# A change to a kernel

A Trainium2 kernel in raw Bass. Each change is traced through the code before it is run; then its result is given, and at the end why.

## The inputs

From the reference program:

~~~python
D_MODEL = 1024
BATCH = 1
SEQ = 1024
DEPTH = 2
DEC_BATCH = 8
DEC_SEQ = 4
PAST_LEN = 256
PAGE_SIZE = 128
N_A_LAYERS = DEPTH // 2
N_B_LAYERS = DEPTH - N_A_LAYERS
N_HEADS = 16
HEAD_DIM = D_MODEL // N_HEADS
CONV_WIDTH = 31
D_FF = 256 * math.ceil(8 * D_MODEL / (3 * 256))
Q_BLOCK = 128
LOGIT_BIAS_INIT = -6.0
RMS_EPS = 1e-6
LN_EPS = 1e-5
kernel_name = 'yoco_conformer_conv_stick_breaking_step'
_drawn_inputs = setup_inputs
def setup_inputs(seed: int = 0) -> dict:
    key = jax.random.key(seed)
    ks = jax.random.split(key, 32)
    f32 = jnp.float32
    n_pages = PAST_LEN // PAGE_SIZE
    n_used = DEC_BATCH * n_pages
    n_phys = n_used + max(1, n_used // 4)
    hd = N_HEADS * HEAD_DIM
    def nrm(k, shape, scale=1.0):
        return jax.random.normal(k, shape, f32) * scale
    page_table = jax.random.permutation(ks[5], n_phys)[:n_used].reshape(DEC_BATCH, n_pages).astype(jnp.int32)
    return {
        'x_prompt': nrm(ks[0], (BATCH, SEQ, D_MODEL)),
        'x_sample': nrm(ks[1], (DEC_BATCH, DEC_SEQ, D_MODEL)),
        'state_conv': nrm(ks[2], (N_A_LAYERS, DEC_BATCH, CONV_WIDTH - 1, D_MODEL), 0.5),
        'cache_k': nrm(ks[3], (n_phys, PAGE_SIZE, N_HEADS, HEAD_DIM)),
        'cache_v': nrm(ks[4], (n_phys, PAGE_SIZE, N_HEADS, HEAD_DIM)),
        'page_table': page_table,
        'norm_mix': 1.0 + nrm(ks[6], (DEPTH, D_MODEL), 0.02),
        'norm_ffn': 1.0 + nrm(ks[7], (DEPTH, D_MODEL), 0.02),
        'conv_w_pw1': nrm(ks[8], (N_A_LAYERS, D_MODEL, 2 * D_MODEL), D_MODEL ** -0.5),
        'conv_b_pw1': nrm(ks[9], (N_A_LAYERS, 2 * D_MODEL), 0.02),
        'conv_w_dw': nrm(ks[10], (N_A_LAYERS, CONV_WIDTH, D_MODEL), CONV_WIDTH ** -0.5),
        'conv_b_dw': nrm(ks[11], (N_A_LAYERS, D_MODEL), 0.02),
        'conv_ln_g': 1.0 + nrm(ks[12], (N_A_LAYERS, D_MODEL), 0.02),
        'conv_ln_b': nrm(ks[13], (N_A_LAYERS, D_MODEL), 0.02),
        'conv_w_pw2': nrm(ks[14], (N_A_LAYERS, D_MODEL, D_MODEL), D_MODEL ** -0.5),
        'conv_b_pw2': nrm(ks[15], (N_A_LAYERS, D_MODEL), 0.02),
        'kv_norm': 1.0 + nrm(ks[16], (D_MODEL,), 0.02),
        'w_kv': nrm(ks[17], (D_MODEL, 2 * hd), D_MODEL ** -0.5),
        'w_q': nrm(ks[18], (N_B_LAYERS, D_MODEL, hd), 0.5 * D_MODEL ** -0.5),
        'w_o': nrm(ks[19], (N_B_LAYERS, hd, D_MODEL), hd ** -0.5),
        'b_logit': LOGIT_BIAS_INIT + nrm(ks[24], (N_B_LAYERS, N_HEADS), 0.5),
        'ffn_w_gate': nrm(ks[20], (DEPTH, D_MODEL, D_FF), D_MODEL ** -0.5),
        'ffn_w_up': nrm(ks[21], (DEPTH, D_MODEL, D_FF), D_MODEL ** -0.5),
        'ffn_w_down': nrm(ks[22], (DEPTH, D_FF, D_MODEL), D_FF ** -0.5),
        'final_norm': 1.0 + nrm(ks[23], (D_MODEL,), 0.02),
    }
def setup_inputs(seed=0):
    import zlib
    import numpy as np
    out = dict(_drawn_inputs(seed))
    spreads = {}
    factors = {'cache_k': 3.433,
     'norm_ffn': 3.001,
     'conv_ln_g': 3.802,
     'conv_ln_b': 4.125,
     'kv_norm': 8.21,
     'w_q': 2.948,
     'final_norm': 8.446,
     'conv_b_pw2': 4.222}
    for name, (base, spread) in spreads.items():
        noise = np.random.default_rng([zlib.crc32(name.encode()), seed]).standard_normal(out[name].shape)
        drawn = base * np.exp(spread * noise) if base else spread * noise
        out[name] = __import__('jax').numpy.asarray(drawn.astype(out[name].dtype))
    for name, factor in factors.items():
        out[name] = (out[name] * factor).astype(out[name].dtype)
    return out
~~~

## The kernel

This version passes the check below. Parts that the changes do not touch are left out, as marked.

~~~python
from contextlib import ExitStack
import numpy as np
import concourse.bass as bass
from concourse import mybir
F32 = mybir.dt.float32
F32R = mybir.dt.float32r
I32 = mybir.dt.int32
ALU = mybir.AluOpType
ACT = mybir.ActivationFunctionType
ds = bass.ds
P = 128
D = 1024
KC = D // P
SEQ = 1024
NB, NQ = 8, 4
NS = NB * NQ
T = SEQ + NS
NTG = 3
TG = T // NTG
PT2 = SEQ - 2 * TG
# ... lines 21 to 23 left out
W = 31
PAD = W - 1
PE_TAPS = 7
LATE_PE_TAPS = (8, 16)
LOOP_CHUNKS = KC - 2
CONV_OPS = 2 * (W - PE_TAPS)
def pe_taps(c):
    return LATE_PE_TAPS[c - LOOP_CHUNKS] if isinstance(c, int) and c >= LOOP_CHUNKS else PE_TAPS
def conv_ops_before(c):
    late = range(LOOP_CHUNKS, c) if isinstance(c, int) else ()
    return c * CONV_OPS - 2 * sum(pe_taps(i) - PE_TAPS for i in late)
SLOT = PAD + NQ
RMS_EPS, LN_EPS = 1e-6, 1e-5
RAW, RING = 2, 4
# ... lines 38 to 44 stand in the diff
LN_EXP_SET = 6
PARAMS = [("g_mix0", 8), ("g_ffn0", 8), ("g_kv", 8), ("g_mix1", 8), ("g_ffn1", 8), ("g_final", 8),
          ("b_pw1", 16), ("b_dw", 8), ("ln_g", 8), ("ln_b", 8), ("b_pw2", 8), ("w_dw", 8 * W)]
NPAR = sum(n for _, n in PARAMS)
U_PW1 = 0
U_PW2 = U_PW1 + 16
U_FFN0 = U_PW2 + 8
U_K = U_FFN0 + 3 * FC
U_V = U_K + 8
U_Q = U_V + 8
U_O = U_Q + 8
U_O2 = U_O + 8
U_FFN1 = U_O2 + 8
UNITS = U_FFN1 + 3 * FC
UNITS_CONV = U_PW2
# ... lines 60 to 67 left out
REST_TILE = {3: 0, 5: 1, 1: 2, 4: 0, 6: 1, 7: 2}
SMALL_REST = {0: 0, 2: P + 1}
REST_FREE = {0: -2, 1: -7, 2: -2, 3: 0, 4: 1, 5: 4, 7: 4}
OUT_CHUNK = {NCHUNK + 3: 0, PAIR - 1: 1}
class Segment:
    def __init__(self, qb, low, n, off):
        self.qb, self.low, self.n = qb, low, n
        self.off = off
        self.cols = slice(off, off + n * P)
        self.first, self.last = low + n == qb + 1, low == 0
def chunk(g):
    off, out = 0, []
    for qb, low, n in HEAD_CHUNKS[g % NCHUNK]:
        out.append(Segment(qb, low, n, off))
        off += n * P
    assert off == QT
# ... lines 84 to 89 left out
PAIR_FIRST, FOUR_FIRST = layer_jobs(2), layer_jobs(4)
# ... lines 91 to 98 left out
def tiles_until(jobs, u, tg=NTG - 1):
# ... lines 100 to 103 left out
def wait_count(eng, semaphore, count):
    if count > 0:
        eng.wait_ge(semaphore, count)
PASSED = [None]
def build(nc, x_t, params, wstream, conv_state, cache_kt, cache_v, page_table, bias_row, bias_dec,
# ... lines 109 to 112 left out
    def sb(name, shape, dt=F32, stack=None):
# ... lines 114 to 121 left out
    par = sb("par", [P, NPAR])
# ... lines 123 to 130 left out
    sq = sb("sq", [P, 2, TG])
    lnv = sb("lnv", [P, TG])
    xg = sb("xg", [P, 3, TG])
    q_dec = sb("q_dec", [P, KC, NB, 2 * NQ])
    with ExitStack() as r:
        cv = sb("cv", [P, KC, T], F32, r)
        us = sb("us", [P, KC, NB, SLOT], F32, r)
        ub = sb("ub", [P, PAD + SEQ], F32, r)
    with ExitStack() as r:
        hh = sb("hh", [P, 4, T], F32R, r)
        hl = sb("hl", [P, 4, T], F32R, r)
        sg = sb("sg", [P, 2, TG], F32, r)
    with ExitStack() as r:
        stage = sb("stage", [P, 2, T], F32, r)
        stage_h = sb("stage_h", [P, 2, SEQ], F32R, r)
        stage_l = sb("stage_l", [P, 2, SEQ], F32R, r)
        vn = sb("vn", [P, 6, QT], F32, r)
    with ExitStack() as r:
        s_sb = sb("s_sb", [P, NZ, QT], F32, r)
        at_sb = sb("at_sb", [P, AT_TILES, QT], F32, r)
        q1_sb = [sb("q1h_sb", [P, SEQ], F32R, r), sb("q1l_sb", [P, SEQ], F32R, r)]
        mask_r = sb("mask_r", [P, P], F32R, r)
        sb("gap", [P, 448], F32, r)
        k_sb = sb("k_sb", [P, 2, SEQ], F32R, r)
        v_sb = sb("v_sb", [P, SEQ // P, 3 * DH], F32, r)
        q0_sb = [sb("q0h_sb", [P, SEQ], F32R, r), sb("q0l_sb", [P, SEQ], F32R, r)]
# ... lines 157 to 159 left out
    with ExitStack() as r:
        kp = sb("kp", [P, 4, KC, P], F32, r)
        vp = sb("vp", [P, 4, D], F32, r)
        kn = sb("kn", [P, KC, NS], F32, r)
        vnew = sb("vnew", [NS, D], F32, r)
        b_dec = sb("b_dec", [1, QT], F32, r)
        one_row = sb("one_row", [1, P], F32, r)
        pages = sb("pages", [1, 2 * NB], I32, r)
        ds_sb = sb("ds_sb", [P, 3, QT], F32, r)
    da_sb = ds_sb
    q_sb = [q0_sb, q1_sb]
    rest_tiles = [ssq[:], xg[:].rearrange("p a t -> p (a t)"), rstd[:]]
    small_rest = sq[:].rearrange("p a t -> p (a t)")
    mask_src = small_rest[:, 2 * TG - P:2 * TG]
    def rest(seg, first, n):
        if seg.qb in SMALL_REST:
            tile, base = small_rest, SMALL_REST[seg.qb]
        else:
            tile, base = rest_tiles[REST_TILE[seg.qb]], SEQ - (seg.qb + 1) * P
        return tile[:, base + first:base + first + n]
    ubs = [ub, ssq]
    diag_memory = (xg[:].rearrange("p a t -> p (a t)"), rstd)
    def diag(k):
        return diag_memory[k // 8][:, k % 8 * P:(k % 8 + 1) * P]
    banks = [ctx.enter_context(nc.psum_tensor(f"bank{i}", [P, 512], F32)) for i in range(8)]
    A, B, DN = banks[0:3], banks[3:6], banks[6:8]
    Z, TB = banks[0:NZ], banks[NZ:6]
    off = {}
    o = 0
    for name, n in PARAMS:
        off[name] = o
        o += n
    def pcol(name, c):
        if isinstance(c, int):
            return par[:, off[name] + c:off[name] + c + 1]
        return par[:, ds(c + off[name], 1)]
    def tgs(tg):
        return slice(tg * TG, (tg + 1) * TG)
    w_in = [sem(f"w_in{i}") for i in range(RAW)]
    w_hi = sem("w_hi")
    w_split = sem("w_split")
    w_done = sem("w_done")
    x_in = [sem(f"x_in{tg}") for tg in range(NTG)]
# ... lines 203 to 206 left out
    class Norm:
        def __init__(self, name):
# ... lines 209 to 211 left out
            self.ln = sem(name + "_ln")
# ... lines 213 to 215 left out
            self.ready = sem(name + "_ready")
    n_mix0, n_ffn0, n_kv, n_ffn1, n_fin = (Norm(n) for n in ("mix0", "ffn0", "kv", "ffn1", "fin"))
    class Requant:
        def __init__(self, name):
            self.rstd = None
            self.xg, self.hi, self.ready = sem(name + "_xg"), sem(name + "_hi"), sem(name + "_ready")
    n_mix1 = Requant("mix1")
    class Glu:
        done = sem("glu_done")
# ... lines 225 to 227 left out
        taps = sem("conv_taps")
        init = sem("conv_init")
        conv = sem("conv_step")
        saved = [sem("conv_saved0"), sem("conv_saved1")]
        dec_saved = sem("conv_dec_saved")
        dec = sem("conv_dec")
        mean = sem("ln_mean")
        cen = sem("ln_cen")
        sq = sem("ln_sq")
        sqr = sem("ln_sqr")
        ln = sem("ln_ln")
# ... lines 239 to 242 left out
        ready = sem("ln_ready")
    class Lin:
        done = sem("lin_done")
# ... lines 246 to 248 left out
    l_pw2, l_k, l_v, l_q, l_o = (Lin(i) for i in range(5))
# ... lines 250 to 258 left out
    class Ffn:
# ... lines 260 to 265 left out
        add = sem("ffn_add")
# ... lines 267 to 270 left out
    class Att:
# ... lines 272 to 280 left out
        keep = sem("z_keep")
# ... lines 282 to 288 left out
    class Dec:
# ... lines 290 to 298 left out
        ln = sem("dec_ln")
# ... lines 300 to 310 left out
    def _(sp):
# ... lines 312 to 314 left out
        def load_units(first, last):
            with sp.Fori(0, (last - first) // 4) as it:
                for s in range(4):
                    u = it * 4 + (first + s)
                    wait_alone(sp, w_split, u + 1)
                    sp.dma_start(w_raw[:, (first + s) % RAW], wstream[ds(u, 1)].rearrange("a p n -> (a p) n"))\
                      .then_inc(w_in[(first + s) % RAW], 16)
# ... lines 322 to 351 left out
        sp.dma_start(kn[:], k_t[:, SEQ:T].rearrange("(c p) t -> p c t", p=P)).then_inc(Dec.new_in, 16)
        sp.dma_start(vnew[:], v_nat[SEQ:T, :]).then_inc(Dec.new_in, 16)
        sp.dma_start(b_dec[:], bias_dec).then_inc(Dec.new_in, 16)
        sp.wait_ge(Dec.page_in, 16)
        def load_page(n, ring, cache, done, landed):
            page = sp.value_load(pages[0:1, n:n + 1], min_val=0, max_val=cache_v.shape[0] - 1)
            sp.wait_ge(done, n + 1)
# ... lines 359 to 368 left out
        for j, (u, tg) in enumerate(OUT_JOBS):
# ... lines 370 to 372 left out
            for n in DEC_SCORES.get(j, ()):
                if n + 4 < 2 * NB:
                    load_keys(n + 4)
            for n in DEC_VALUES.get(j, ()):
                if n + 4 < 2 * NB:
# ... lines 378 to 383 left out
    def _(pool):
# ... lines 385 to 392 left out
        pool.affine_select(out=ident[:], in_=ident[:], compare_op=ALU.not_equal, fill=1.0, base=0,
                           pattern=[[-1, P]], channel_multiplier=1).then_inc(consts, 1)
        pool.affine_select(out=neg_tri[:], in_=neg_tri[:], compare_op=ALU.is_ge, fill=0.0, base=0,
                           pattern=[[-1, P]], channel_multiplier=1).then_inc(consts, 1)
        pool.memset(ub[:, 0:PAD], 0.0).then_inc(consts, 1)
        def split_unit(u):
            wait_alone(pool, w_in[u % RAW], (u // RAW + 1) * 16)
            wait_alone(pool, w_done, u + 2)
            pool.tensor_copy(wh[:, u % RING], w_raw[:, u % RAW]).then_inc(w_hi, 1)
            pool.wait_ge(w_hi, u + 1)
            pool.tensor_tensor(wl[:, u % RING], w_raw[:, u % RAW], wh[:, u % RING].bitcast(F32), ALU.subtract)\
                .then_inc(w_split, 1)
        def split_units(first, last):
            with pool.Fori(0, (last - first) // 4) as it:
                for s in range(4):
                    u = it * 4 + (first + s)
                    q, r = divmod(first + s, RAW)
                    pool.wait_ge(w_in[r], (it * (4 // RAW) + (q + 1)) * 16)
                    wait_alone(pool, w_done, u + 2)
                    slot = (first + s) % RING
                    pool.tensor_copy(wh[:, slot], w_raw[:, r]).then_inc(w_hi, 1)
                    pool.wait_ge(w_hi, u + 1)
                    pool.tensor_tensor(wl[:, slot], w_raw[:, r], wh[:, slot].bitcast(F32), ALU.subtract)\
                        .then_inc(w_split, 1)
# ... lines 417 to 442 stand in the diff
        pool.memset(mask_src, MASKED).then_inc(Att.mask_src, 1)
        pool.wait_ge(Att.mask_src, 1)
        pool.affine_select(out=mask_src, in_=mask_src, compare_op=ALU.is_ge, fill=0.0, base=0,
                           pattern=[[1, P]], channel_multiplier=-1).then_inc(Att.mask_src, 1)
        for n in range(2):
            pool.wait_ge(k_stored[n], 5 * 16 * (KC // 2))
        for n in range(6):
            pool.wait_ge(v_stored[n], 16 * (3 * KC // 6))
        pool.memset(v_sb[:, :, DH:2 * DH], 0.0).then_inc(Att.v_zero, 1)
        def att_weights(g):
            pool.wait_ge(Att.sig, g + 1)
            pool.wait_ge(Att.rest, g + 1)
            for seg in chunk(g):
                tile = s_sb[:, g % NZ, seg.cols]
                ins = pool.tensor_tensor(tile, rest(seg, seg.low * P + 1, seg.n * P), tile, ALU.mult)
# ... lines 458 to 462 left out
        def dec_mask(done, tile):
            v = tile.rearrange("p (c b e q) -> p c b e q", c=KC, b=NB, e=2)
            for n, (base, pat, mul) in enumerate((
                    (0, [[-NQ, NB], [0, 2], [0, NQ]], 1),
                    (-1, [[NQ, NB], [0, 2], [1, NQ]], -1))):
                for c in range(KC):
                    if n:
                        pool.wait_ge(done, c + 1)
                    pool.affine_select(out=v[:, c], in_=v[:, c], compare_op=ALU.is_ge, fill=0.0, base=base,
                                       pattern=pat, channel_multiplier=mul).then_inc(done, 1)
# ... lines 473 to 475 left out
        dec_mask(Dec.s_mask, ds_sb[0:NS, 2, :])
        split_unit(U_O + 6)
        pool.wait_ge(Dec.a, 1)
        dec_mask(Dec.a_mask, da_sb[0:NS, 2, :])
# ... lines 480 to 483 left out
    def _(act):
# ... lines 485 to 487 left out
        for tg in range(NTG):
            act.dma_start(x[:, :, tgs(tg)], x_t[:, tgs(tg)].rearrange("(c p) t -> p c t", p=P)).then_inc(x_in[tg], 16)
        act.dma_start(par[:], params).then_inc(par_in, 16)
        act.dma_start(us[:], conv_state).then_inc(us_in, 16)
        act.sem_inc(Glu.saved[0], 16)
        act.sem_inc(Glu.saved[1], 16)
# ... lines 494 to 497 left out
        def inv_rms(n, tg, bank):
# ... lines 499 to 501 left out
            act.activation(lnv[:], bank[:, 0:TG], ACT.Ln, bias=eps[:, 0:1]).then_inc(n.ln, 1)
            act.wait_ge(n.ln, tg + 1)
            act.activation(rstd[:, tgs(tg)], lnv[:], ACT.Exp, scale=-0.5).then_inc(n.rstd, 1)
        def split_norm(n, tg):
            for c in range(KC):
                j = tg * KC + c
                act.wait_ge(n.xg, j + 1)
                act.activation(xh[:, c, tgs(tg)], xg[:, j % 3], ACT.Copy).then_inc(n.hi, 1)
# ... lines 510 to 516 left out
        for tg in range(NTG):
            act.wait_ge(x_in[tg], 16)
            for c in range(KC):
                square(n_mix0, tg * KC + c, x[:, c, tgs(tg)])
        norm(n_mix0, lambda tg: A[tg])
        act.wait_ge(par_in, 16)
        act.wait_ge(n_mix0.ready, NTG * KC)
        def conv_chunk(it, u):
            c = it * 2 + u
            taps = pe_taps(c)
            wait_alone(act, Glu.taps, c + 1)
            for k in range(taps):
                mm = act.activation(diag(k), ident[:], ACT.Copy, scale=pcol("w_dw", c * W + (W - taps + k)))
            mm.then_inc(Glu.diag, 1)
            for tg in range(NTG):
                j = it * (2 * NTG) + (u * NTG + tg)
                act.wait_ge(Glu.done, j + 1)
                wait_alone(act, Glu.out, j + 3)
                act.activation(sq[:, tg % 2], B[tg][:, 0:TG], ACT.Sigmoid, bias=pcol("b_pw1", c + KC))\
                   .then_inc(Glu.sig, 1)
            wait_alone(act, Glu.out, it * (2 * NTG) + (u * NTG + 3 + NTG))
            act.dma_start(u_tail[ds(c, 1)].rearrange("a p n -> (a p) n"), ubs[u][:, SEQ:SEQ + PAD])\
               .then_inc(Glu.saved[u], 16)
            wait_alone(act, Glu.taps, c + 2)
            for h in range(2):
                ins = act.activation(cv[:, ds(c, 1), h * QT:(h + 1) * QT].rearrange("p a t -> p (a t)"), DN[h][:],
                                     ACT.Identity, bias=pcol("b_dw", c))
# ... lines 544 to 549 left out
        act.dma_start(us_tail, us[:]).then_inc(Glu.dec_saved, 16)
        def ln_squares(tg):
            for c in range(KC):
                j = tg * KC + c
                act.wait_ge(Glu.cen, j + 1)
                act.wait_ge(Glu.sqr, j + 1)
                act.activation(sq[:, j % 2], cv[:, c, tgs(tg)], ACT.Square).then_inc(Glu.sq, 1)
        def ln_tail(tg):
            table(LN_EXP_SET)
            act.wait_ge(Glu.sqr, 2 + (tg + 1) * KC)
            if tg:
                act.wait_ge(Glu.rstd, tg)
            act.activation(lnv[:], DN[tg % 2][:, 0:TG], ACT.Ln, bias=eps[:, 1:2]).then_inc(Glu.ln, 1)
            act.wait_ge(Glu.ln, tg + 1)
            act.activation(rstd[:, tgs(tg)], lnv[:], ACT.Exp, scale=-0.5).then_inc(Glu.rstd, 1)
            for c in range(KC):
                j = tg * KC + c
                act.wait_ge(Glu.y, j + 1)
                if j >= 3:
                    act.wait_ge(Glu.ready, j - 2)
                act.activation(xg[:, j % 3], cv[:, c, tgs(tg)], ACT.Silu, bias=pcol("ln_b", c),
# ... lines 571 to 582 stand in the diff
                square(n, j, x[:, u, tgs(tg)])
        residual_squares(l_pw2, n_ffn0)
        norm(n_ffn0, lambda tg: DN[tg % 2])
        def ffn(f, n_next):
            def tile(it, jj, cc, parity, tg):
                j = it * 6 + (f.hidden + jj)
                act.wait_ge(f.up, j + 1)
                act.wait_ge(f.mul, j + 2)
                act.activation(sg[:, jj % 2], A[jj % 3][:, 0:TG], ACT.Silu).then_inc(f.silu, 1)
                act.wait_ge(f.mul, j + 4)
                act.activation(hh[:, 2 * parity + cc, tgs(tg)], B[jj % 3][:, 0:TG], ACT.Copy).then_inc(f.hi, 1)
            def group(it, parity, jobs=GROUP_JOBS):
                for jj, (cc, tg) in enumerate(jobs):
                    tile(it, jj, cc, parity, tg)
# ... lines 597 to 602 left out
            for tg in range(NTG):
                for c in range(KC):
                    j = tg * KC + c
                    act.wait_ge(f.add, f.outs + 2 + 24 * (NG - 1) + j + 1)
                    square(n_next, j, x[:, c, tgs(tg)])
        act.wait_ge(Glu.dec_saved, 16)
        for n in range(2):
            act.wait_ge(Glu.saved[n], 16 * (KC // 2 + 1))
        ffn(f0, n_kv)
        norm(n_kv, lambda tg: B[tg])
        def project_out(l, out, scr, stored, scale):
            base = 0 if l is l_k else NTG * KC
            per_chunk = (4 + (out is not None)) * 16
            def store(c):
                act.wait_ge(l.out, l.base + 6 + tiles_until(PAIR_FIRST, c))
                act.wait_ge(kq_lo, base + tiles_until(PAIR_FIRST, c))
                if out is not None:
                    act.dma_start(out[c * P:(c + 1) * P, :], stage[:, c % 2]).then_inc(stored[c % 2], 16)
                for e in range(2):
                    for i, part in enumerate((stage_h, stage_l)):
                        act.dma_start(scr[2 * c + e, i], part[DH * e:DH * (e + 1), c % 2].bitcast(F32))\
                           .then_inc(stored[c % 2], 16)
            for j, (c, tg) in enumerate(PAIR_FIRST):
                if c >= 2 and tg == 0:
                    act.wait_ge(stored[c % 2], per_chunk * (c // 2))
                    if out is None:
                        act.wait_ge(q_bd, 2 * (c - 1))
                n = TG if tg < NTG - 1 else PT2
                act.wait_ge(l.done, l.base + j + 1)
                act.activation(stage[:, c % 2, tgs(tg)], banks[j % 6][:, 0:TG], ACT.Copy, scale=scale)
                act.activation(stage_h[:, c % 2, tg * TG:tg * TG + n], banks[j % 6][:, 0:n], ACT.Copy, scale=scale)\
# ... lines 634 to 648 left out
        for j, (c, tg) in enumerate(PAIR_LAST):
# ... lines 650 to 653 left out
            act.wait_ge(l_v.done, l_v.base + j + 1)
            act.activation(stage[:, c % 2, tgs(tg)], banks[j % 6][:, 0:TG], ACT.Copy).then_inc(l_v.out, 1)
            if tg == NTG - 1 and 0 < c < KC - 1:
                store_values(c - 1)
        for tg in range(NTG):
# ... lines 659 to 663 left out
        def att_sigmoids(g):
# ... lines 665 to 667 left out
            act.activation(s_sb[:, g % NZ], Z[g % NZ][:], ACT.Sigmoid, bias=b_sb[:, h:h + 1]).then_inc(Att.sig, 1)
            act.activation(Z[g % NZ][:], Z[g % NZ][:], ACT.Sigmoid, bias=nb_sb[:, h:h + 1], scale=-1.0)\
               .then_inc(Att.keep, 1)
# ... lines 671 to 674 left out
        def att_out(g):
            it, qt = g // PAIR, OUT_CHUNK[g % PAIR]
            act.wait_ge(Att.av, g + 1)
            act.activation(xh[:, it, qt * QT:(qt + 1) * QT], DN[qt][:], ACT.Copy).then_inc(Att.o_hi, 1)
# ... lines 679 to 687 left out
        def dec_softplus():
            for n, (i, rows) in enumerate(((2, NS), (1, P), (0, P))):
# ... lines 690 to 692 left out
                act.activation(ds_sb[0:rows, i], ds_sb[0:rows, i], ACT.Ln, bias=1.0).then_inc(Dec.ln, 1)
# ... lines 694 to 697 left out
        def dec_out():
            act.wait_ge(Dec.pv, 4 + 2 * NB + KC)
# ... lines 700 to 704 left out
        for j, (u, tg) in enumerate(OUT_JOBS):
            act.wait_ge(l_o.out, l_o.base + j + 7)
# ... lines 707 to 720 left out
        for tg in range(NTG):
            inv_rms(n_fin, tg, B[tg])
        for tg in range(NTG):
            for c in range(KC):
                act.wait_ge(n_fin.xg, tg * KC + c + 1)
                act.dma_start(y_t[c * P:(c + 1) * P, tgs(tg)], x[:, c, tgs(tg)]).then_inc(y_out, 16)
        act.wait_ge(y_out, 16 * NTG * KC)
    @block.vector
    def _(v):
# ... lines 730 to 734 left out
        v.sem_inc(Ffn.add, 2)
        v.sem_inc(Ffn.lo, 3)
        def clear_ssq(n):
            v.memset(ssq[:], 0.0).then_inc(n.ssq, 2)
        def add_square(n, tg, jj, base=0):
            v.wait_ge(n.sq, base + (jj + 1))
            v.wait_ge(n.ssq, base + (jj + 2))
            v.tensor_tensor(ssq[:, tgs(tg)], ssq[:, tgs(tg)], sq[:, jj % 2], ALU.add).then_inc(n.ssq, 1)
        def normalise(n, g_name, tg):
            if n.rstd is not None:
                v.wait_ge(n.rstd, tg + 1)
            for c in range(KC + 1):
                j = tg * KC + c
                if c < KC:
                    if j >= 3:
                        v.wait_ge(n.ready, j - 2)
                    v.scalar_tensor_tensor(out=xg[:, j % 3], in0=x[:, c, tgs(tg)], scalar=pcol(g_name, c),
                                           in1=rstd[:, tgs(tg)], op0=ALU.mult, op1=ALU.mult).then_inc(n.xg, 1)
                if c:
                    v.wait_ge(n.hi, j)
                    v.tensor_tensor(xl[:, c - 1, tgs(tg)], xg[:, (j - 1) % 3],
                                    xh[:, c - 1, tgs(tg)].bitcast(F32), ALU.subtract).then_inc(n.ready, 1)
        clear_ssq(n_mix0)
        for tg in range(NTG):
# ... lines 759 to 761 left out
        for tg in range(NTG):
# ... lines 763 to 767 left out
        def glu_rows(half, u):
            c = half * 2 + u
            for tg in range(NTG):
                v.wait_ge(Glu.sig, c * NTG + (tg + 1))
                if tg == 0:
                    v.wait_ge(Glu.saved[u], half * 16 + 16)
                    v.wait_ge(Glu.conv, c * CONV_OPS + CONV_OPS)
                n = TG if tg < NTG - 1 else PT2
                ins = v.scalar_tensor_tensor(out=ubs[u][:, PAD + tg * TG:PAD + tg * TG + n], in0=A[tg][:, 0:n],
                                             scalar=pcol("b_pw1", c), in1=sq[:, tg % 2, 0:n],
                                             op0=ALU.add, op1=ALU.mult)
                if tg == NTG - 1:
                    row = us[:, c, :, PAD:SLOT] if isinstance(c, int) else \
                        us[:, ds(c, 1), :, PAD:SLOT].rearrange("p a b q -> p (a b) q")
                    ins = v.scalar_tensor_tensor(
                        out=row, in0=A[tg][:, PT2:TG].rearrange("p (b q) -> p b q", q=NQ), scalar=pcol("b_pw1", c),
                        in1=sq[:, tg % 2, PT2:TG].rearrange("p (b q) -> p b q", q=NQ), op0=ALU.add, op1=ALU.mult)
                ins.then_inc(Glu.out, 1)
        def conv(half, u):
            c = half * 2 + u
            v.wait_ge(Glu.init, c + 1)
            done = conv_ops_before(c) + 2 * CONV_OPS
            for k in range(W - pe_taps(c)):
                tap = par[:, off["w_dw"] + c * W + k:off["w_dw"] + c * W + k + 1] if isinstance(c, int) else \
                    par[:, ds(c * W + (off["w_dw"] + k), 1)]
                for h in range(2):
                    out = cv[:, c, h * QT:(h + 1) * QT] if isinstance(c, int) else \
                        cv[:, ds(c, 1), h * QT:(h + 1) * QT].rearrange("p a t -> p (a t)")
                    if k:
                        v.wait_ge(Glu.conv, done + (2 * k + h - 1))
                    v.scalar_tensor_tensor(out=out, in0=ubs[u][:, h * QT + k:h * QT + k + QT], scalar=tap, in1=out,
                                           op0=ALU.mult, op1=ALU.add).then_inc(Glu.conv, 1)
# ... lines 800 to 808 left out
        def ln_centre(tg):
            v.wait_ge(Glu.mean, tg + 1)
            for c in range(KC):
                v.tensor_tensor(cv[:, c, tgs(tg)], cv[:, c, tgs(tg)], A[tg][:, 0:TG], ALU.subtract)\
                 .then_inc(Glu.cen, 1)
        def ln_scale(tg):
            v.wait_ge(Glu.rstd, tg + 1)
            for c in range(KC + 1):
                j = tg * KC + c
                if c < KC:
                    v.tensor_tensor(cv[:, c, tgs(tg)], cv[:, c, tgs(tg)], rstd[:, tgs(tg)], ALU.mult)\
                     .then_inc(Glu.y, 1)
                if c:
                    v.wait_ge(Glu.hi, j)
                    v.tensor_tensor(xl[:, c - 1, tgs(tg)], xg[:, (j - 1) % 3],
                                    xh[:, c - 1, tgs(tg)].bitcast(F32), ALU.subtract).then_inc(Glu.ready, 1)
        ln_centre(0)
        ln_centre(1)
        ln_scale(0)
        ln_centre(2)
        ln_scale(1)
        ln_scale(2)
        def residual(l, n, bias):
            clear_ssq(n)
# ... lines 833 to 843 stand in the diff
        v.wait_ge(Glu.saved[1], 16 * (KC // 2 + 1))
        residual(l_pw2, n_ffn0, "b_pw2")
        for tg in range(NTG):
            normalise(n_ffn0, "g_ffn0", tg)
        def ffn(f, n_next):
            def group(it, parity, jobs=GROUP_JOBS):
                for jj, (cc, tg) in enumerate(jobs):
                    j = it * 6 + (f.hidden + jj)
                    hidden = B[jj % 3][:, 0:TG]
                    v.wait_ge(f.silu, j + 1)
                    v.tensor_tensor(hidden, hidden, sg[:, jj % 2], ALU.mult).then_inc(f.mul, 1)
                    v.wait_ge(f.hi, j + 3)
                    slot = 2 * parity + cc
                    v.tensor_tensor(hl[:, slot, tgs(tg)], hidden, hh[:, slot, tgs(tg)].bitcast(F32),
                                    ALU.subtract).then_inc(f.lo, 1)
            def down(it):
                for c in range(KC):
                    for tg in range(NTG):
                        n = c * NTG + tg
                        v.wait_ge(f.down, it * 24 + (f.outs + n + 2))
                        v.tensor_tensor(x[:, c, tgs(tg)], DN[n % 2][:, 0:TG], x[:, c, tgs(tg)], ALU.add)\
                         .then_inc(f.add, 1)
# ... lines 866 to 871 left out
            clear_ssq(n_next)
            for tg in range(NTG):
                for c in range(KC):
                    j = tg * KC + c
                    v.wait_ge(f.down, f.outs + (NG - 1) * 24 + j + 2)
                    v.tensor_tensor(x[:, c, tgs(tg)], DN[j % 2][:, 0:TG], x[:, c, tgs(tg)], ALU.add)\
                     .then_inc(f.add, 1)
                    if j:
                        add_square(n_next, (j - 1) // KC, j - 1)
            add_square(n_next, NTG - 1, NTG * KC - 1)
        ffn(f0, n_kv)
        for tg in range(NTG):
            normalise(n_kv, "g_kv", tg)
        def stage_lo(l, c, tg):
            n = TG if tg < NTG - 1 else PT2
            v.wait_ge(l.out, l.base + 6 + tiles_until(PAIR_FIRST, c, tg))
            if c >= 2 and tg == 0:
                v.wait_ge(k_stored[c % 2] if l is l_k else q_stored[c % 2], (5 if l is l_k else 4) * 16 * (c // 2))
            cols = slice(tg * TG, tg * TG + n)
            v.tensor_tensor(stage_l[:, c % 2, cols], stage[:, c % 2, cols], stage_h[:, c % 2, cols].bitcast(F32),
                            ALU.subtract).then_inc(kq_lo, 1)
        for c, tg in PAIR_FIRST:
            stage_lo(l_k, c, tg)
        def values(chunks):
            for n in range(3 * chunks.start, 3 * chunks.stop):
# ... lines 897 to 899 left out
                if n % 3 < 2:
                    v.tensor_copy(vn[:, n % 6, :], DN[n % 2][:, :]).then_inc(v_copy, 1)
                else:
                    v.tensor_copy(vn[0:NS, n % 6, 0:P], DN[n % 2][0:NS, 0:P]).then_inc(v_copy, 1)
        values(slice(0, KC - 2))
        for tg in range(NTG):
            v.wait_ge(l_v.done, l_v.base + tiles_until(PAIR_LAST, KC - 1, tg))
# ... lines 907 to 909 left out
        for c, tg in PAIR_FIRST:
            stage_lo(l_q, c, tg)
            if tg == NTG - 1:
                for e in range(2):
                    rows = slice(DH * e, DH * e + DH)
                    v.tensor_copy(q_dec[rows, c, :, NQ * e:NQ * e + NQ],
                                  stage[rows, c % 2, SEQ:T].rearrange("p (b q) -> p b q", q=NQ)).then_inc(q_bd, 1)
        def att_rest(g):
            head = place(g)[2]
            v.wait_ge(Att.keep, g + 1)
# ... lines 920 to 932 left out
        def att_out(g):
            it, qt = g // PAIR, OUT_CHUNK[g % PAIR]
            cols = slice(qt * QT, (qt + 1) * QT)
# ... lines 936 to 945 left out
        for qb, base in SMALL_REST.items():
            v.memset(small_rest[:, base + (qb + 1) * P:base + (qb + 1) * P + 1], 1.0)
        v.wait_ge(Att.b_in, 16)
        v.tensor_scalar(nb_sb[:], b_sb[:], -1.0, None, ALU.mult).then_inc(Att.const, 2)
# ... lines 950 to 957 left out
        def dec_max():
# ... lines 959 to 961 left out
            for n, (i, rows) in enumerate(((2, NS), (1, P), (0, P))):
                v.wait_ge(Dec.ln, n + 1)
# ... lines 964 to 974 left out
        for j, (u, tg) in enumerate(OUT_JOBS):
            xt = x[:, u, tgs(tg)]
            v.wait_ge(l_o.done, l_o.base + j + 1)
            v.tensor_tensor(xt, banks[3 + j % 3][:, 0:TG], xt, ALU.add).then_inc(l_o.out, 1)
# ... lines 979 to 987 left out
        for tg in range(NTG):
            v.wait_ge(n_fin.rstd, tg + 1)
            for c in range(KC):
                v.scalar_tensor_tensor(out=x[:, c, tgs(tg)], in0=x[:, c, tgs(tg)], scalar=pcol("g_final", c),
                                       in1=rstd[:, tgs(tg)], op0=ALU.mult, op1=ALU.mult).then_inc(n_fin.xg, 1)
    @block.tensor
    def _(pe):
        pe.sem_inc(w_done, RING)
        pe.sem_inc(Glu.sqr, 2)
        pe.sem_inc(Glu.taps, 1)
# ... lines 998 to 1000 left out
        def unit_ready(u):
            pe.wait_ge(w_split, u + (1 + RAW))
        def project(slot, tg, bank, done, release, ready=None, between=None):
            out = bank[:, 0:TG]
            first = True
            for k in range(KC):
                if ready is not None:
                    pe.wait_ge(ready[0], ready[1] + k + 1)
                w = slice(k * P, (k + 1) * P)
                for i, (a, b) in enumerate(((wh, xh), (wh, xl), (wl, xh))):
                    mm = pe.matmul(out, a[:, slot, w], b[:, k, tgs(tg)], start=(k == 0 and i == 0),
                                   stop=(k == KC - 1 and i == 2))
                    if first and release:
                        mm.then_inc(w_done, 1)
                    first = False
                if between is not None:
                    between(k)
            if done is not None:
                mm.then_inc(done, 1)
        def mean_square(n, tg, bank, count):
            pe.wait_ge(n.ssq, 2 + count)
            pe.matmul(bank[:, 0:TG], mean_w[:], ssq[:, tgs(tg)], start=True, stop=True).then_inc(n.ms, 1)
        def linear(l, first_unit, jobs, ready, after=None):
            for j, (u, tg) in enumerate(jobs):
                if tg == 0:
                    unit_ready(first_unit + u)
                pe.wait_ge(l.out, l.base + j + 1)
                release = j == 0 or jobs[j - 1] == (u - 1, NTG - 1)
                new_group = ready is not None and j == jobs.index((0, tg))
                project((first_unit + u) % RING, tg, banks[j % 6], l.done, release, (ready, tg * KC) if new_group else None)
                if after is not None:
                    after(j)
        pe.wait_ge(consts, 7)
        for tg in range(NTG):
            mean_square(n_mix0, tg, A[tg], (tg + 1) * KC)
        def conv_chunk(it, u):
            unit_ready(it * 4 + 2 * u)
            unit_ready(it * 4 + (2 * u + 1))
            for tg in range(NTG):
                pe.wait_ge(Glu.out, it * (2 * NTG) + (u * NTG + tg + 1))
                ready = (n_mix0.ready, tg * KC) if u == 0 else None
                project(2 * u, tg, A[tg], None, tg == 0, ready)
                project(2 * u + 1, tg, B[tg], Glu.done, tg == NTG - 1)
            taps = pe_taps(it * 2 + u)
            pe.wait_ge(Glu.diag, it * 2 + (u + 1))
            pe.wait_ge(Glu.out, it * (2 * NTG) + (u * NTG + NTG + 3))
            for h in range(2):
                for k in range(taps):
                    at = h * QT + W - taps + k
                    mm = pe.matmul(DN[h][:], diag(k), ubs[u][:, at:at + QT], start=(k == 0), stop=(k == taps - 1))
            mm.then_inc(Glu.taps, 1)
        for it in range(KC // 2):
            conv_chunk(it, 0)
            conv_chunk(it, 1)
# ... lines 1055 to 1082 stand in the diff
                for jj, (cc, tg) in enumerate(jobs):
                    if tg == 0:
                        unit_ready(unit + 2 * cc)
                        unit_ready(unit + (2 * cc + 1))
                    pe.wait_ge(f.lo, it * 6 + (f.hidden + jj + 1))
                    s = (first_slot[parity] + 2 * cc) % RING
                    before_done = jj == 0 or (cc == 1 and jobs[jj - 1] == (0, NTG - 1))
                    project(s, tg, A[jj % 3], None, before_done, (ready, tg * KC) if cc == 0 and ready else None)
                    project(s + 1, tg, B[jj % 3], f.up, tg == NTG - 1)
            def down_tile(s, parity, c, tg, n, it, release):
                pe.wait_ge(f.add, it * 24 + (f.outs + n + 1))
                first = True
                for kk in range(2):
                    w = slice(((c % 4) * 2 + kk) * P, ((c % 4) * 2 + kk + 1) * P)
                    for i, (a, b) in enumerate(((wh, hh), (wh, hl), (wl, hh))):
                        mm = pe.matmul(DN[n % 2][:, 0:TG], a[:, s + c // 4, w], b[:, 2 * parity + kk, tgs(tg)],
                                       start=first, stop=(kk == 1 and i == 2))
                        if first and release:
                            mm.then_inc(w_done, 1)
                        first = False
                mm.then_inc(f.down, 1)
            def down(it, unit, s, parity):
                pe.wait_ge(f.lo, it * 6 + (f.hidden + 9))
                for c in range(KC):
                    if c % 4 == 0:
                        unit_ready(unit + c // 4)
                    for tg in range(NTG):
                        down_tile(s, parity, c, tg, c * NTG + tg, it, c % 4 == 0 and tg == 0)
            s0 = first_unit % RING
            first_slot = {0: s0}
            gate_up(0, first_unit, 0, n_in.ready)
            for it in range(NG // 2):
                base = it * 12 + (first_unit + 4)
                first_slot = {1: s0, 0: (s0 + 2) % RING}
                gate_up(it * 2 + 1, base, 1, None)
                down(it * 2, base + 4, s0, 0)
                gate_up(it * 2 + 2, base + 6, 0, None)
                down(it * 2 + 1, base + 10, (s0 + 2) % RING, 1)
            unit = first_unit + 3 * FC - 2
            unit_ready(unit)
            unit_ready(unit + 1)
            pe.wait_ge(f.lo, f.hidden + (NG - 1) * 6 + 9)
            for tg in range(NTG):
                for c in range(KC):
                    release = (tg == 0 and c == 0) or (tg == NTG - 1 and c == KC // 2)
                    down_tile(s0, 0, c, tg, tg * KC + c, NG - 1, release)
                if tg:
                    mean_square(n_next, tg - 1, B[tg - 1], tg * KC)
            mean_square(n_next, NTG - 1, B[NTG - 1], NTG * KC)
        ffn(f0, U_FFN0, n_ffn0, n_kv)
        linear(l_k, U_K, PAIR_FIRST, n_kv.ready)
        def turn(c):
            pe.wait_ge(l_v.out, l_v.base + 6 + tiles_until(PAIR_LAST, c))
# ... lines 1136 to 1160 left out
        def att_turn(g):
            pe.wait_ge(Att.a, g + 1)
            wait_count(pe, Att.at[g % 2], g // 2)
            for b in range(QT // P):
                cols = slice(b * P, (b + 1) * P)
# ... lines 1166 to 1185 left out
        pe.wait_ge(l_q.out, l_q.base + 6 + NTG * KC)
# ... lines 1187 to 1200 left out
        def dec_scores(n, c):
# ... lines 1202 to 1204 left out
            cols = slice(c * NB * 8 + b * 8, c * NB * 8 + b * 8 + 8)
# ... lines 1206 to 1227 left out
        def dec_new_values():
            pe.wait_ge(Dec.a_mask, 2 * KC)
            for c in range(KC):
                pe.matmul(DN[0][:, c * 64:(c + 1) * 64], vnew[:, c * P:(c + 1) * P],
                          da_sb[0:NS, 2, c * 64:(c + 1) * 64], start=False, stop=True, skip_group_check=True)                  .then_inc(Dec.pv, 1)
        def dec_values(n, c):
# ... lines 1234 to 1238 left out
            cols = slice(c * NB * 8 + b * 8, c * NB * 8 + b * 8 + 8)
# ... lines 1240 to 1250 left out
        for j, (u, tg) in enumerate(OUT_JOBS):
# ... lines 1252 to 1267 left out
            pe.wait_ge(l_o.out, l_o.base + j + 4)
            project(unit % RING, tg, banks[3 + j % 3], l_o.done, tg != 1, None, decode_between(j))
        pe.wait_ge(n_ffn1.ln, 1)
# ... lines 1271 to 1284 left out
def kernel(x_prompt, x_sample, state_conv, cache_k, cache_v, page_table, norm_mix, norm_ffn, conv_w_pw1, conv_b_pw1,
# ... lines 1286 to 1330 left out
    us = r["us_tail"][..., NQ:].transpose(2, 3, 1, 0).reshape(NB, PAD, D)
# ... lines 1332 to 1336 left out
~~~

## The check

Each version is built for the chip and then run in the instruction-level simulator with its race detector on. The run must end, and the outputs must be finite and agree with the reference within bounds. A version can fail by a data race, a semaphore race, a deadlock, NaN or inf, wrong values, a read of memory that it has not written, or a refusal by the build. The simulator fills memory that was never written with NaN and refuses most reads of bytes that still belong to an earlier tile.

## Change 1, to the kernel above

~~~diff
--- before.py
+++ after.py
@@ -38,7 +38,6 @@
 QT = 512
 CLIP = 30.0
 MASKED = -1e30
-DEC_SPLIT = 6
 NZ = 4
 LEAD = 5
 AT_TILES = 3
@@ -417,26 +416,36 @@
         split_units(0, UNITS_CONV)
         pool.wait_ge(us_in, 16)
         w_all = par[:, off["w_dw"]:off["w_dw"] + KC * W].rearrange("p (c k) -> p c k", k=W)
-        taps = q_dec[:].rearrange("p c b q -> p (c b q)").rearrange("p (n c b q) -> p n c b q", n=2, c=KC, b=NB)
-        def decode_conv(part, chunks):
-            count = part * 2 * W
-            shape = [P, chunks.stop - chunks.start, NB, NQ]
-            acc = cv[:, chunks, SEQ:T].rearrange("p c (b q) -> p c b q", q=NQ)
-            def per_chunk(cols):
-                return cols.unsqueeze(2).unsqueeze(3).to_broadcast(shape)
-            bias = per_chunk(par[:, off["b_dw"] + chunks.start:off["b_dw"] + chunks.stop])
-            pool.wait_ge(Glu.out, 3 + NTG * chunks.stop)
-            for k in range(W):
-                tap = taps[:, k % 2, chunks]
-                if k >= 2:
-                    pool.wait_ge(Glu.dec, count + 2 * k - 2)
-                pool.tensor_tensor(tap, us[:, chunks, :, k:k + NQ], per_chunk(w_all[:, chunks, k]), ALU.mult)\
-                    .then_inc(Glu.dec, 1)
-                pool.wait_ge(Glu.dec, count + 2 * k + 1)
-                pool.tensor_tensor(acc, tap, bias if k == 0 else acc, ALU.add).then_inc(Glu.dec, 1)
-        decode_conv(0, slice(0, DEC_SPLIT))
-        decode_conv(1, slice(DEC_SPLIT, KC))
-        pool.wait_ge(Glu.dec, 4 * W)
+        half = NB // 2
+        products = q_dec[:].rearrange("p c b q -> p (c b q)")[:, 0:half * NQ * W]
+        step = 0
+        def windows(c, b):
+            first = us[:, c, b:b + half, 0:NQ]
+            return bass.AP(first.tensor, first.offset, [*first.ap, [1, W]])
+        for c in range(KC):
+            pool.wait_ge(Glu.out, 3 + NTG * (c + 1))
+            taps = w_all[:, c].unsqueeze(1).unsqueeze(1).to_broadcast([P, half, NQ, W])
+            for b in (0, half):
+                if step:
+                    pool.wait_ge(Glu.dec, step)
+                pool.tensor_tensor(products.rearrange("p (b q k) -> p b q k", b=half, q=NQ), windows(c, b), taps,
+                                   ALU.mult).then_inc(Glu.dec, 1)
+                terms = products.rearrange("p (n k) -> p n k", k=W)
+                for keep, add in ((15, 16), (8, 8), (4, 4), (2, 2)):
+                    pool.wait_ge(Glu.dec, step + 1)
+                    pool.tensor_tensor(terms[:, :, 0:keep], terms[:, :, 0:keep], terms[:, :, add:add + keep],
+                                       ALU.add).then_inc(Glu.dec, 1)
+                    step += 1
+                pool.wait_ge(Glu.dec, step + 1)
+                pool.tensor_tensor(cv[:, c, SEQ + b * NQ:SEQ + (b + half) * NQ].unsqueeze(2), terms[:, :, 0:1],
+                                   terms[:, :, 1:2], ALU.add).then_inc(Glu.dec, 1)
+                step += 2
+            pool.wait_ge(Glu.dec, step)
+            pool.tensor_tensor(cv[:, c, SEQ:T], cv[:, c, SEQ:T],
+                               par[:, off["b_dw"] + c:off["b_dw"] + c + 1].to_broadcast([P, NS]), ALU.add)\
+                .then_inc(Glu.dec, 1)
+            step += 1
+        pool.wait_ge(Glu.dec, step)
         pool.memset(q_dec[:], 0.0).then_inc(q_zero, 1)
         split_units(UNITS_CONV, UNITS_ATT)
         pool.wait_ge(n_kv.ready, NTG * KC)
@@ -571,12 +580,9 @@
                                scale=pcol("ln_g", c)).then_inc(Glu.act, 1)
                 act.wait_ge(Glu.act, j + 1)
                 act.activation(xh[:, c, tgs(tg)], xg[:, j % 3], ACT.Copy).then_inc(Glu.hi, 1)
-        ln_squares(0)
-        ln_squares(1)
-        ln_tail(0)
-        ln_squares(2)
-        ln_tail(1)
-        ln_tail(2)
+        for tg in range(NTG):
+            ln_squares(tg)
+            ln_tail(tg)
         def residual_squares(l, n):
             for j, (u, tg) in enumerate(FOUR_FIRST):
                 act.wait_ge(l.out, l.base + j + 7)
@@ -833,11 +839,8 @@
             for j, (u, tg) in enumerate(FOUR_FIRST):
                 xt = x[:, u, tgs(tg)]
                 v.wait_ge(l.done, l.base + j + 1)
-                if bias:
-                    v.scalar_tensor_tensor(out=xt, in0=banks[j % 6][:, 0:TG], scalar=pcol(bias, u),
-                                           in1=xt, op0=ALU.add, op1=ALU.add).then_inc(l.out, 1)
-                else:
-                    v.tensor_tensor(xt, banks[j % 6][:, 0:TG], xt, ALU.add).then_inc(l.out, 1)
+                v.scalar_tensor_tensor(out=xt, in0=B[j % 3][:, 0:TG], scalar=pcol(bias, u),
+                                       in1=xt, op0=ALU.add, op1=ALU.add).then_inc(l.out, 1)
                 if j:
                     add_square(n, FOUR_FIRST[j - 1][1], j - 1)
             add_square(n, NTG - 1, KC * NTG - 1)
@@ -1055,28 +1058,34 @@
         pe.wait_ge(Glu.out, 3 + NTG * KC)
         for c in range(KC):
             pe.wait_ge(Glu.conv, conv_ops_before(c + 1) + 2 * CONV_OPS)
-            if c == 0 or c == DEC_SPLIT:
-                pe.wait_ge(Glu.dec, 2 * W if c == 0 else 4 * W)
+            pe.wait_ge(Glu.dec, 13 * (c + 1))
             for tg in range(NTG):
                 mm = pe.matmul(A[tg][:, 0:TG], mean_w[:], cv[:, c, tgs(tg)], start=(c == 0), stop=(c == KC - 1))
                 if c == KC - 1:
                     mm.then_inc(Glu.mean, 1)
-        for tg in range(NTG):
+        def ln_square_sums(tg):
             for c in range(KC):
                 pe.wait_ge(Glu.sq, tg * KC + c + 1)
                 if tg == 2 and c == 0:
                     pe.wait_ge(Glu.ln, 1)
                 pe.matmul(DN[tg % 2][:, 0:TG], mean_w[:], sq[:, (tg * KC + c) % 2], start=(c == 0), stop=(c == KC - 1))\
                   .then_inc(Glu.sqr, 1)
-        def residual_linear(l, first_unit, ready, n):
-            if l is l_pw2:
-                pe.wait_ge(Glu.cen, NTG * KC)
-            linear(l, first_unit, FOUR_FIRST, ready)
-            for tg in range(NTG):
-                if tg == 2:
-                    pe.wait_ge(n.ln, 1)
-                mean_square(n, tg, DN[tg % 2], (KC - 1) * NTG + tg + 1)
-        residual_linear(l_pw2, U_PW2, Glu.ready, n_ffn0)
+        ln_square_sums(0)
+        for j, (u, tg) in enumerate(FOUR_FIRST):
+            if tg == 0:
+                unit_ready(U_PW2 + u)
+            pe.wait_ge(l_pw2.out, l_pw2.base + j + 4)
+            release = j == 0 or FOUR_FIRST[j - 1] == (u - 1, NTG - 1)
+            ready = (Glu.ready, tg * KC) if j == FOUR_FIRST.index((0, tg)) else None
+            project((U_PW2 + u) % RING, tg, B[j % 3], l_pw2.done, release, ready)
+            if j == 0:
+                ln_square_sums(1)
+            elif j == 4:
+                ln_square_sums(2)
+        for tg in range(NTG):
+            if tg == 2:
+                pe.wait_ge(n_ffn0.ln, 1)
+            mean_square(n_ffn0, tg, DN[tg % 2], (KC - 1) * NTG + tg + 1)
         def ffn(f, first_unit, n_in, n_next):
             def gate_up(it, unit, parity, ready):
                 jobs = GROUP_JOBS if ready is None else FIRST_GROUP_JOBS
~~~

### Trace

1. The diff, in order.
- Constants: `DEC_SPLIT = 6` goes. Its two printed uses go too.
- GpSimd: the two-part decode convolution becomes, per chunk and half batch, one product over `products` (496 floats of `q_dec`) and a tree of adds, and per chunk a bias add. It touches `us`, `par`, `q_dec`, `cv[:, c, SEQ:T]` and `Glu.dec`.
- ScalarE: the LN order becomes squares and tail for tg 0, then 1, then 2.
- VectorE `residual`: it reads `B[j % 3]` instead of `banks[j % 6]`, and the bias is always added.
- TensorE: the mean matmuls wait `Glu.dec` at 13*(c+1). The LN square sums become `ln_square_sums(tg)`, interleaved with the pw2 jobs. These jobs write `B[j % 3]` and wait `l_pw2.out` at base+j+4. The wait for `Glu.cen` goes.

2. Do the counts of `Glu.dec` agree? At c=0, b=0, step is 0: the product makes 1. The four adds wait 1, 2, 3, 4 and make 5. Step is then 4, the last add waits 5 and makes 6, and `step += 2` gives 6. The second half waits 6 and ends at 12. The bias waits 12 and makes 13. Chunk 3 ends at 52 and chunk 7 at 104. `pe.wait_ge(Glu.dec, 13 * (c + 1))` matches each of them.

3. Does the tree sum 31 terms? Keep 15, add 16 folds 16..30 onto 0..14 and leaves 15 alone, so 16 remain. Then 8, 4 and 2 remain, and the last instruction adds terms 0 and 1. Every stage waits for the one before, so the eight Q7 cores do not matter. Correct.

4. Is the window in bounds? `us[:, c, b:b + half, 0:NQ]` with `[1, W]` appended gives partition, 4 (step 34), 4 (step 1), 31 (step 1). The largest position is 3+30 = 33, and SLOT is 34. The appended step is along the partition and dim 0 stays the row step, as the Trainium skill's SBUF page requires. The product takes 4*4*31 = 496 of `q_dec`'s 8*8*8 = 512 floats. All operands are F32 in SBUF, legal for GpSimd, and each has at most three free dims.

5. Are the operands ready? The new rows of `us` for chunk c are written before the third `Glu.out` increment of that chunk, and GpSimd waits `3 + NTG * (c + 1)`. Between halves, `pool.wait_ge(Glu.dec, step)` covers the reuse of `products`. `q_dec` is cleared only after `pool.wait_ge(Glu.dec, step)` at 104. Closed.

6. Is the release count for three banks right? The old `linear` waits base+j+1 over six banks. ScalarE's `act.wait_ge(l.out, l.base + j + 7)` takes job j's result as present at base+j+7. So base+6 is the level before any pw2 result. Reusing `B[j % 3]` needs job j-3 evacuated, which is base+6+(j-3)+1 = base+j+4. The printed wait is exactly that. Jobs 0, 1, 2 wait base+4, 5, 6 and go through. Job 3 waits base+7, so it needs the VectorE add of job 0. The priming line is left out, but the count just given fixes its meaning.

7. Do the LN sums share `DN` safely? tg 2 reuses `DN[0]` after `pe.wait_ge(Glu.ln, 1)`. `sq[j % 2]` is reused by ScalarE after `Glu.sqr` at j+1, with the initial 2 from `pe.sem_inc(Glu.sqr, 2)`. The dropped `Glu.cen` wait guarded A, which pw2 no longer writes. The FFN's first write of A waits for `n_ffn0.ready`, which follows the centring in VectorE's queue. No collision shows.

8. Can every engine advance through the interleaving? Start with tg 0. ScalarE runs `ln_squares(0)`, TensorE `ln_square_sums(0)` brings `Glu.sqr` to 10, and `ln_tail(0)` waits `2 + 8` and gives `Glu.rstd` = 1. VectorE's `ln_scale(0)` works with the tail and brings `Glu.ready` to 8. TensorE job 0 waits `Glu.ready` 1 to 8 and runs, writing `B[0]`.

9. After job 0, `ln_square_sums(1)` runs with `ln_squares(1)`, bringing `Glu.sqr` to 18. `ln_tail(1)` waits 18 and gives `Glu.rstd` = 2. VectorE does `ln_centre(2)` and `ln_scale(1)`, the latter bringing `Glu.ready` to 16. ScalarE enters `ln_squares(2)`: j=16 waits `Glu.sqr` 17 and j=17 waits 18, both met. j=18 waits 19, so it needs the first sum of tg 2.

10. Where does TensorE issue that sum? Only at `elif j == 4: ln_square_sums(2)`, after job 4. Jobs 1 and 2 pass on base+5 and base+6 and write `B[1]` and `B[2]`. Job 3 is `pe.wait_ge(l_pw2.out, l_pw2.base + 7)`, whatever (u, tg) it carries in the omitted `layer_jobs`.

11. Who raises `l_pw2.out` to base+7? VectorE, in `residual`, with `.then_inc(l.out, 1)` for j=0. Has VectorE reached it? Its printed order is `ln_scale(1)`, `ln_scale(2)`, then `v.wait_ge(Glu.saved[1], ...)` and `residual(l_pw2, n_ffn0, "b_pw2")`. `ln_scale(2)` begins with `v.wait_ge(Glu.rstd, 3)`. The third `Glu.rstd` comes only from ScalarE's `ln_tail(2)`, behind `act.wait_ge(Glu.sqr, 26)` and behind the squares stopped at j=18.

12. The cycle, then: TensorE job 3 waits for VectorE's residual 0. VectorE waits in `ln_scale(2)` for ScalarE's `ln_tail(2)`. ScalarE waits for `Glu.sqr` 19, which needs TensorE's `ln_square_sums(2)`, and that stands after job 4 in TensorE's stream. Each wait is in program order on its own engine, so nothing later can slip past it. Could six banks have hidden this? They would release job 3 at base+4. The change to base+j+4 over three banks is what makes job 3 depend on the residual.

13. Does GpSimd or the weight ring offer a way out? Neither increments `Glu.sqr`, `Glu.rstd` or `l_pw2.out` in any printed line. GpSimd's split of units 16 to 19 only feeds TensorE. Lines 730 to 734 hold VectorE's initial increments. More priming there would break ScalarE's reading of base+j+7, which the passing kernel relies on.

14. Weighing. The decode convolution, its counts and its window close. The new bank reuse is counted correctly, yet its wait sits ahead of the tg 2 sums while VectorE starts the residuals only after all three scales. That stop is met on every schedule, at pw2 job 3, with `Glu.sqr` at 18 and `Glu.rstd` at 2. No race or wrong value was found ahead of it. The forecast is a deadlock.

Verdict before the run: it deadlocks (chance of passing: 3 in 100).

### Result

The version deadlocked.

~~~text
DeadlockException: Deadlock detected!
simulate(): machine quiescent with 53 timeline(s) still parked — deadlock:
  core 0 I-1117: parked on SemWait { wait: SyncWait { sync_type: semaphore, id: 105, ant_name: Some("w_done"), wait_mode: sem_ge_reg, wait_value: None, wait_reg: Some("Pool_tmp_1114") }, receive_overhead_ns: 8 }
  core 0 I-2437: parked on SemWait { wait: SyncWait { sync_type: semaphore, id: 170, ant_name: Some("ln_sqr"), wait_mode: sem_ge_imm, wait_value: Some(19), wait_reg: None }, receive_overhead_ns: 8 }
  core 0 I-5820: parked on SemWait { wait: SyncWait { sync_type: semaphore, id: 172, ant_name: Some("ln_rstd"), wait_mode: sem_ge_imm, wait_value: Some(3), wait_reg: None }, receive_overhead_ns: 7 }
[cut]
~~~

## Trying a fix

Steps 8 to 12 found this: ScalarE's I-2437 waits for `ln_sqr` 19, VectorE's I-5820 for `ln_rstd` 3. The sums for tg 2 must precede job 3, the first job that needs a residual; `j == 2` supplies that and keeps three banks.

~~~diff
--- before.py
+++ after.py
@@ -1081,5 +1081,5 @@
             if j == 0:
                 ln_square_sums(1)
-            elif j == 4:
+            elif j == 2:
                 ln_square_sums(2)
         for tg in range(NTG):
~~~

Jobs 0 to 2 need no residual. The tg 2 sums then bring `Glu.sqr` to 26, `ln_tail(2)` gives `Glu.rstd` 3, and VectorE reaches residual 0, which releases job 3. The sums use DN, apart from B, after `Glu.ln` 1. If the left-out job order put a tg 2 job in the first three, it would still stop; that is unlikely. A race later in the kernel, hidden by the stop, is the remaining risk. Chance of passing: 87 in 100.

The patched version passed the check.

The run bears out the forecast: with the tg 2 sums after job 2 the program ends and passes; it was not run on a chip. The patch cures the fault and keeps the change. It gives up issuing jobs 3 and 4 ahead of those sums. "must precede job 3" holds for VectorE's order as printed, not in general: with VectorE's residual adds of jobs 0 and 1 between `ln_scale(1)` and `ln_scale(2)`, jobs 3 and 4 could run ahead of those sums. The add of job 0 alone would free job 3 but leave job 4 waiting for that of job 1. The forecast's remark on job order was a guess at left-out lines.

## Why change 1 failed

Each engine meets its waits in program order, so a job that reuses a bank may stand ahead of sums only if the evacuation it waits for, that of the bank's earlier result, can happen without them. The rule comes from the code's streams and semaphores. Before the change TensorE issued all LN sums ahead of the first pw2 job, so no bank wait of a pw2 job could hold them back. A chip would hang too, as an unsatisfiable set of waits; the Trainium skill's page Debugging Trainium Hangs names that among the usual causes.

The trace in hindsight. The forecast was right. Steps 9 to 12 decided it, and they hold. Step 1 miscounts: the diff removes three printed uses of `DEC_SPLIT`, two in the `decode_conv` calls and one in TensorE's mean loop, not two. Nothing rests on that. Step 6 derived the priming of `l_pw2.out` from ScalarE's base+j+7, since the line is left out; the patched version keeps the wait at base+j+4 and passes, which agrees with it. In step 10 the wait of job 3 rests on no job order, but jobs 1 and 2 pass only if neither is a tg 2 job. That order is in the left-out `layer_jobs`; the pass of the patched version bears it out, and a tg 2 job there would only have stopped TensorE sooner. The patched version leaves the decode convolution of steps 2 to 5 as it was, so its pass supports that part in the simulator.

To carry over. When sums are interleaved among jobs that share fewer banks, take each job ahead of the sums that waits for an evacuation, and check that the evacuating engine can reach that evacuation without needing a sum issued later in the job engine's stream.
